# A change to a kernel

A Trainium2 kernel in raw Bass. Each change is traced through the code before it is run; then its result is given, and at the end why.

## The inputs

From the reference program:

~~~python
D_MODEL = 1024
BATCH = 1
SEQ = 512
DEPTH = 1
NSA_HEADS = 8
NSA_KV_GROUPS = 2
NSA_HPG = NSA_HEADS // NSA_KV_GROUPS
NSA_HEAD_DIM = 64
CMP_BLOCK = 32
CMP_STRIDE = 16
CMP_HIDDEN = 256
SLC_BLOCK = 64
SLC_COUNT = 16
WINDOW = 512
Q_BLOCK = 128
ROPE_THETA = 500000.0
ROPE_DIM = NSA_HEAD_DIM // 4
RET_HEADS = 4
RET_HEAD_DIM = 128
RET_CHUNK = 128
RET_ROT_BASE = 10000.0
MLP_HIDDEN = 4 * D_MODEL
NORM_EPS = 1e-6
NEG = -1e30
BIG = 1e30
NSA_Q_W = NSA_HEADS * NSA_HEAD_DIM
NSA_KV_W = NSA_KV_GROUPS * NSA_HEAD_DIM
RET_W = RET_HEADS * RET_HEAD_DIM
IN_SIZES = (NSA_Q_W, NSA_KV_W, NSA_KV_W, NSA_KV_W, NSA_KV_W, NSA_KV_W, NSA_KV_W, 3 * NSA_HEADS,
            RET_W, RET_W, RET_W, RET_W, D_MODEL, D_MODEL)
IN_WIDTH = sum(IN_SIZES)
CHUNK = 64
HEAD_DIM = 64
FOX_HEADS = 8
DSA_HEADS = 8
IDX_HEADS = 8
IDX_DIM = 32
TOPK_MAX = 256
ROPE_FRACTION = 4
D_FF = 2816
N_SUBLAYERS = 3
FOX_WIDTH = FOX_HEADS * HEAD_DIM
DSA_WIDTH = DSA_HEADS * HEAD_DIM
D_IN = sum(IN_SIZES_2)
def setup_inputs(seed=0):
    out = dict(first_inputs(seed))
    for name, value in second_inputs(seed + 1).items():
        if name != "x":
            out[name + "_2"] = value
    return out
def setup_inputs(seed=0):
    import zlib
    import numpy as np
    out = dict(_drawn_inputs(seed))
    spreads = {}
    factors = {'norm_mix': 3.777,
     'cmp_pos_k': 8.0,
     'cmp_pos_v': 3.876,
     'norm_mlp': 3.072,
     'norm_final': 2.802,
     'ada_b_2': 3.493,
     'norm_g_2': 4.241,
     'fox_f_bias_2': 64.0,
     'fox_qk_g_2': 8.0,
     'dsa_qk_g_2': 8.0}
    for name, (base, spread) in spreads.items():
        noise = np.random.default_rng([zlib.crc32(name.encode()), seed]).standard_normal(out[name].shape)
        drawn = base * np.exp(spread * noise) if base else spread * noise
        out[name] = jnp.asarray(drawn.astype(out[name].dtype))
    for name, factor in factors.items():
        out[name] = (out[name] * factor).astype(out[name].dtype)
    return out
~~~

## The kernel

This version passes the check below. Parts that the changes do not touch are left out, as marked.

~~~python
import math
from contextlib import ExitStack
import numpy as np
import concourse.bass as bass
from concourse import mybir
F32 = mybir.dt.float32
F32R = mybir.dt.float32r
I32 = mybir.dt.int32
ALU = mybir.AluOpType
ACT = mybir.ActivationFunctionType
AX = mybir.AxisListType.X
P = 128
S = 512
NT = S // P
# ... lines 15 to 17 left out
SLOTS = 4
# ... lines 19 to 24 left out
W1 = dict(q=0, kc=512, vc=640, ks=768, vs=896, kw=1024, vw=1152, gates=1280, rq=1304, rk=1816, rv=2328, rg=2840,
          ga=3352, gb=4376)
W2 = dict(fq=0, fk=512, fv=1024, ff=1536, dq=1544, dk=2056, dv=2120, iq=2184, ik=2440, iw=2472, ga=2480, gb=3504)
MLP_H = 4096
# ... lines 29 to 40 stand in the diff
    at, n = {}, 0
    for name, count in (("nsa", 10), ("rq", 4), ("cmpk", 4), ("rk", 4), ("cmpv", 4), ("rvg", 8), ("mixb1", 12), ("mixa1", 12), ("out1", 8),
                        ("up0", 16), ("down0", 16), ("up1", 16), ("down1", 16),
                        ("f1up0", 24), ("f1down0", 12), ("f1up1", 20), ("f1down1", 10),
                        ("fox", 8), ("dsa", 11), ("mixa2", 12), ("mixb2", 12), ("out2", 8),
                        ("f2up0", 24), ("f2down0", 12), ("f2up1", 20), ("f2down1", 10)):
        at[name] = n
        n += count
    return at, n
AT, N_SLABS = weight_stream()
def proj_blocks():
    rope = lambda t, i, trig, perm, scale=1.0: ("rope", t, i, trig, perm, scale)
    nsa = [("B", W1["q"] + 128 * b, 256, True, [rope("qT", 2 * b + c, 0, C_PN, 0.125) for c in range(2)]) for b in range(2)]
# ... lines 54 to 56 left out
    rq = [("B", W1["rq"] + 256 * b, 128, False, [rope("rqT", 2 * b + c, 1, C_PR) for c in range(2)]) for b in range(2)]
    rk = [("B", W1["rk"] + 256 * b, 128, False,
# ... lines 59 to 64 left out
    dsa = [("K", W2["dk"], 0, False, [("normrope", "dkT", 0, 3, 0, C_PN), rope("ikT", 0, 1, C_PI)])]
# ... lines 66 to 68 left out
    dsa += [("A", W2["fv"] + 256 * b, 128, ("fv", 256 * b)) for b in range(2)]
    return nsa, rq, rk, rvg, fox, dsa
def plan_projection(blocks):
    chunks, per_block = [], []
    for n, b in enumerate(blocks):
        mine = []
        if b[0] in "BK":
            for c in b[4]:
                if c[0] in ("rope", "norm", "normrope"):
                    mine.append(len(chunks))
                    chunks.append(c)
        per_block.append(mine)
# ... lines 81 to 90 stand in the diff
    with ExitStack() as ctx:
        def sem(name):
            return ctx.enter_context(nc.semaphore(name))
        base = 16512
        used = [base]
        def sb(name, shape, dt=F32, at=None):
            size = int(np.prod(shape[1:])) * 4
            if at is None:
                at = used[0]
                used[0] += (size + 31) // 32 * 32
                assert used[0] <= 229344, used[0]
            return nc.alloc_sbuf_tensor_at(name, list(shape), dt, offset=at)
# ... lines 103 to 115 left out
        rqT, rkT, qT, srg, kvT, rv = (t4(n, a) for n, a in (("rqT", 0), ("rkT", 8), ("qT", 16), ("srg", 24),
# ... lines 117 to 152 left out
        trig = sb("trig", [P, 2, 2, S])
        cst = sb("cst", [P, C_END])
# ... lines 155 to 159 left out
        st = sb("st", [P, 4, S])
        tmp = sb("tmp", [P, 4, S])
        rstd = sb("rstd", [P, S])
        gtil, gsq, gfin = sb("gtil", [P, 8]), sb("gsq", [P, 8]), sb("gfin", [P, 8])
        early, root = sb("early", [P, 8]), sb("root", [P, 6, NT])
        hidrow = rstd[:, :].rearrange("p (v n) -> p v n", v=2)
        narrowT = rstd
        Pb = sb("Pb", [P, 2, S])
        posi = sb("posi", [P, S], I32, used[0])
        PT = sb("PT", [P, 2, S])
        SQ = [Pb[:, 0, :], Pb[:, 1, :], PT[:, 0, :], PT[:, 1, :]]
# ... lines 171 to 189 left out
        BUF = dict(rqT=rqT, rkT=rkT, qT=qT, srg=srg, kvT=kvT, rv=rv, vrow=vrow, fqT=fqT, fkT=fkT, dqT=dqT, fv=fv,
                   iqT=iqT, ikT=ikT, dkT=dkT)
        ps = ctx.enter_context(nc.psum_tensor("ps", [P, 8, S], F32))
        col = lambda c, n=1: cst[:, c:c + n]
# ... lines 194 to 198 left out
        w_landed = [sem(f"w_landed{i}") for i in range(SLOTS)]
        w_hi = sem("w_hi")
        w_split = sem("w_split")
        w_used = sem("w_used")
        ld_x = [sem(f"ld_x{t}") for t in range(NT)]
        ld_rest, ld_misc = sem("ld_rest"), sem("ld_misc")
        x_summed = sem("x_summed")
        ld_cst, ld_rows, ld_pos, ld_dmat, ld_w2 =  (sem(n) for n in ("ld_cst", "ld_rows", "ld_pos",
                                                                          "ld_dmat", "ld_w2"))
        ld_wsm = sem("ld_wsm")
        wsm_hi, wsm_ready = sem("wsm_hi"), sem("wsm_ready")
        x_turned, x_ready = sem("x_turned"), sem("x_ready")
        vec_turned, vec_ready, vec_scaled = sem("vec_turned"), sem("vec_ready"), sem("vec_scaled")
        cond_sig, cond_ready = sem("cond_sig"), sem("cond_ready")
        ada_landed = [sem(f"ada_landed{i}") for i in range(ADA_SLOTS)]
        mod_added, mod_turned, mod_summed = (sem(n) for n in ("mod_added", "mod_turned", "mod_summed"))
        trig_arg, trig_ready = sem("trig_arg"), sem("trig_ready")
        n_add, n_rcp, n_all = sem("n_add"), sem("n_rcp"), sem("n_all")
        lt_sq, lt_add, lt_sum, lt_root, lt_rcp, lt_all = (sem(n) for n in ("lt_sq", "lt_add", "lt_sum", "lt_root", "lt_rcp", "lt_all"))
        gf_sq, root_ready, dn_scaled = sem("gf_sq"), sem("root_ready"), sem("dn_scaled")
        n_sq, n_sum, n_root, n_t, n_hi, h_ready = (sem(n) for n in ("n_sq", "n_sum", "n_root", "n_t", "n_hi", "h_ready"))
        dve = sem("dve_chain")
# ... lines 221 to 226 stand in the diff
            sem(n) for n in ("cm_shift", "cm_blk", "cm_sig", "cm_hid", "cm_turn", "cm_hidT", "cm_out", "cm_done"))
        f_z, f_e, f_l, f_scan, f_copied, f_hi, f_ready = (sem(n) for n in ("f_z", "f_e", "f_l", "f_scan",
                                                                            "f_copied", "f_hi", "f_ready"))
        ix_mm, ix_relu, ix_acc = sem("ix_mm"), sem("ix_relu"), sem("ix_acc")
        mx_ready, ix_sel = sem("mx_ready"), sem("ix_sel")
        dn_done = sem("dn_done")
        up_mm, up_relu, up_t, up_hi, up_ready = (sem(n) for n in ("up_mm", "up_relu", "up_t", "up_hi", "up_ready"))
        ff_g, ff_u, ff_sig, ff_m1, ff_m2, ff_hi, ff_ready = (sem(n) for n in ("ff_g", "ff_u", "ff_sig", "ff_m1", "ff_m2",
                                                                              "ff_hi", "ff_ready"))
        y_turned, y_ready, y_stored = sem("y_turned"), sem("y_ready"), sem("y_stored")
        BL = dict(zip(("nsa", "rq", "rk", "rvg", "fox", "dsa"), proj_blocks()))
        PLAN = {name: plan_projection(b) for name, b in BL.items()}
        G0, P0, R0, SL0 = {}, {}, {}, {}
        g = p = r = sl = 0
        n_out = {"A": 4, "G": 2, "B": 2, "K": 6}
        for name, blocks in BL.items():
# ... lines 243 to 249 left out
        post_event, last_event = {}, {}
# ... lines 251 to 259 left out
        for name in BL:
            for v in range(len(PLAN[name][0])):
                SLOT_FREE[name, v] = slot_event.get(v % 4, -1) + 1
# ... lines 263 to 265 left out
        for name in BL:
            for turn in PLAN[name][1]:
                for kind, v in turn:
                    if kind == "ms":
# ... lines 270 to 275 stand in the diff
        for name, blocks in BL.items():
            g, s = G0[name], AT[name]
            for b in blocks:
                s += {"A": 2, "B": 2, "K": 1, "G": 0}[b[0]]
                for x in range(n_out[b[0]]):
                    if b[0] != "G" and x == {"A": 3, "B": 1, "K": 3}[b[0]]:
# ... lines 282 to 293 left out
        SHIFT = {3: mod[:, 0:8], 4: mod[:, 24:32], 5: mod[:, 48:56]}
# ... lines 295 to 311 left out
        SELECTED = [0, 0, 4, 12, 20, 27, 34, 40, 46, 57, 68, 78, 88, 96, 102, 102, 102, 102, 102]
        at_qk, at_max, at_exp, at_nrm, at_tr, at_pt, at_pv, at_hi, at_done = (
            {ph: sem(f"{ph}_{w}") for ph in ("nsa", "fd")} for w in ("qk", "max", "exp", "nrm", "tr", "pt", "pv", "hi", "done"))
# ... lines 315 to 332 left out
        def _(sp):
            def load(s, src, after=None):
                slot = AT_SLOT(s)
# ... lines 336 to 340 left out
                if len(src.shape) == 4:
                    for g in range(2):
                        dst = raw[:, slot, :].rearrange("p (k g n) -> p k g n", k=src.shape[1], g=2)[:, :, g, :]
                        sp.dma_start(dst, src[:, :, g, :]).then_inc(w_landed[slot], 16)
                    return
                for a in (0, 64):
                    dst = raw[a:a + 64, slot, :]
                    if len(src.shape) == 3:
                        dst = dst.rearrange("p (k n) -> p k n", k=src.shape[1])
# ... lines 350 to 370 left out
            def load_rows(name, w, k0):
                s0 = AT[name]
                K = DOWN_K[name]
# ... lines 374 to 450 left out
        def _(pool):
            def low(s, i=None):
                slot = s % SLOTS
# ... lines 454 to 483 left out
        def _(pe):
# ... lines 485 to 497 left out
            def norm(n):
# ... lines 499 to 515 left out
            def idle(n, count):
# ... lines 517 to 519 left out
                hi, _ = slab(s, 8)
# ... lines 521 to 527 left out
            def spread(n, bank):
                for t in range(NT):
                    mm = pe.matmul(ps[:, bank, t * P:t * P + P], root[:, n, t:t + 1].broadcast_to([P, P]), ident,
# ... lines 531 to 534 left out
                token_sums(LATE[e][7], 6, True, True).then_inc(lt_sum, 1)
            def late_spread(e):
                pe.wait_ge(lt_rcp, e + 1)
                spread(1 + e, 7).then_inc(lt_all, 1)
# ... lines 539 to 550 stand in the diff
                for n in range(len(blocks) + 2):
                    if n < len(blocks):
                        b = blocks[n]
                        if b[0] == "B":
# ... lines 555 to 590 left out
                        elif b[0] == "G":
# ... lines 592 to 597 left out
                            pe.wait_ge(pj_ev, g + 1)
# ... lines 599 to 604 left out
                        else:
# ... lines 606 to 618 left out
                            pe.wait_ge(pj_ev, g)
                            for rowsrc in (dkrow, ikrow):
                                bk = bank(g)
                                for t in range(NT):
                                    mm = pe.transpose(ps[:, bk, t * P:t * P + P], rowsrc[:, t, :], ident)
                                mm.then_inc(pj_mm, 1)
# ... lines 625 to 647 stand in the diff
            def retention():
                def pv(x):
                    h, j = x // NT, x % NT
# ... lines 651 to 653 left out
                    pe.matmul(ps[:, 3 + h % 2, j * P:S], rv[:, j, h * P:h * P + P], tmp[:, x % 4, 0:S - j * P],
                              start=j == 0, stop=j == NT - 1).then_inc(rt_pv, 1)
                pe.wait_ge(pj_dve, PEND["rvg"])
                pe.wait_ge(pj_ev, GEND["rvg"])
# ... lines 658 to 666 left out
                    if x % NT == 2 and 6 <= x:
                        head_sum(x // NT - 1)
            def compress_hidden(kv):
# ... lines 670 to 675 stand in the diff
                    hi, lo = slab(s)
                    for k in range(4):
                        kk = 4 * q + k
# ... lines 679 to 681 left out
            def compress_out():
                pe.wait_ge(cm_hid, 2)
                pe.wait_ge(ld_w2, 32)
                pe.wait_ge(pj_dve, PEND["rvg"])
                for kv in range(2):
                    for hc in range(2):
                        at = (2 * kv + hc) * 64
# ... lines 689 to 743 left out
            def nsa_attention():
# ... lines 745 to 754 left out
                def turn(u, j):
# ... lines 756 to 842 left out
            def fd_attention():
                def score_pair(u, p):
                    kind, i, cc = UNITS2[u]
# ... lines 846 to 863 left out
                def turn(u, j):
# ... lines 865 to 874 left out
                def values(u, j):
                    kind, i, cc = UNITS2[u]
# ... lines 877 to 959 left out
            def up(h):
                s0, u0 = AT[f"up{h}"], 16 * h
                def blocks(i, first=False, before=()):
                    for b in range(2):
                        for q in range(2):
# ... lines 965 to 969 left out
                            for x in range(8):
                                opening = first and h == 0 and b == 0
                                c, k = (x % 2, x // 2) if opening else (x // 4, x % 4)
                                ch, kk = 2 * b + c, 4 * q + k
# ... lines 974 to 986 left out
                turn = lambda b: lambda: turn_modulation(b)
                turns = ({2: {1: turn(0)}, 3: {0: lambda: late_sum(0), 3: lambda: (turn_modulation(1), late_spread(0))}},
# ... lines 989 to 991 left out
            def ffn_up(f, h, hn):
# ... lines 993 to 995 left out
                def blocks(i, first=False, before=()):
# ... lines 997 to 1020 left out
                if f == 0 and h == 0:
                    turn = lambda b: lambda: turn_modulation(b)
                    turns = {0: {3: turn(5)}, 1: {3: turn(6)}, 3: {0: lambda: late_sum(1), 3: turn(7)},
# ... lines 1024 to 1097 left out
        def _(sc):
            def high(s, i=None, per=SLOTS):
                if i is None and s >= N_SLABS:
                    return
                slot = s % SLOTS
# ... lines 1103 to 1122 left out
            def norm(n, late=()):
# ... lines 1124 to 1159 left out
                for m in range(KD):
# ... lines 1161 to 1163 left out
                    if n in SHIFT:
                        sc.activation(hhi[:, m, :], st[:, 2 + m % 2, :], ACT.Identity,
                                      bias=SHIFT[n][:, m:m + 1]).then_inc(n_hi, 1)
                    else:
                        sc.activation(hhi[:, m, :], st[:, 2 + m % 2, :], ACT.Copy).then_inc(n_hi, 1)
            def plain_highs(n, late):
                for m in range(KD):
                    sc.wait_ge(x_ready, X_BEFORE_NORM[n] + m + 1)
                    sc.activation(hhi[:, m, :], xT[:, m, :], ACT.Identity, scale=GAIN[n][:, m:m + 1]).then_inc(n_hi, 1)
                for s in late:
                    high(s)
# ... lines 1175 to 1184 stand in the diff
                        hooks[n]()
                    if n < len(BL[name]):
                        b = BL[name][n]
                        if b[0] == "K":
                            sc.wait_ge(pj_ev, GEND["fox"])
                            sc.activation(ikrow.rearrange("p t (a d) -> p t a d", a=4),
                                          rowS[:, :, 8:40].unsqueeze(2).broadcast_to([P, NT, 4, 32]), ACT.Copy)
                            for t in range(NT):
                                sc.wait_ge(*OUT_DONE[g])
                                sc.activation(dvrow[:, t, :], ps[:, g % 4, 64:128], ACT.Copy)
                                sc.activation(dkrow[:, t, :].rearrange("p (a d) -> p a d", a=2),
                                              ps[:, g % 4, 0:64].unsqueeze(1).broadcast_to([P, 2, 64]), ACT.Copy)\
                                  .then_inc(pj_ev, 1)
                                g += 1
                        for c in (b[4] if b[0] in "BK" else ()):
                            sc.wait_ge(*OUT_DONE[g])
                            o = ps[:, g % 4, :]
                            if c[0] == "copy":
                                sc.activation(BUF[c[1]][:, c[2], :], o, ACT.Copy).then_inc(pj_ev, 1)
# ... lines 1204 to 1209 stand in the diff
                            else:
                                if SLOT_FREE[name, v]:
                                    sc.wait_ge(pj_dve, SLOT_FREE[name, v])
                                scale = c[5] if c[0] == "rope" else 1.0
                                a = sc.activation(st[:, v % 4, :], o, ACT.Copy, scale=scale)
                                if c[0] != "rope":
                                    if msq >= 4:
                                        sc.wait_ge(pj_dve, MS_EVENT[msq - 4] + 1)
# ... lines 1218 to 1223 stand in the diff
                            for t in range(NT):
                                sc.wait_ge(*OUT_DONE[g])
                                sc.activation(BUF[b[3][0]][:, t, b[3][1]:b[3][1] + 256], ps[:, g % 4, 0:256], ACT.Copy)\
                                  .then_inc(pj_ev, 1)
                                g += 1
                        if b[0] == "G":
                            w = b[1]
                            sc.wait_ge(*OUT_DONE[g])
                            sc.activation(narrowT[0:w, :], ps[0:w, g % 4, :], ACT.Copy).then_inc(pj_ev, 1)
                            sc.wait_ge(*OUT_DONE[g + 1])
                            rows_of = ps[:, (g + 1) % 4, 0:NT * w].rearrange("p (t n) -> p t n", t=NT)
                            if b[2] == "gates":
                                sc.activation(gates[:, :, :], rows_of, ACT.Sigmoid).then_inc(pj_ev, 1)
# ... lines 1237 to 1248 stand in the diff
                            s += 1
            def retention_high(h):
                sc.wait_ge(rt_o, h + 1)
                sc.activation(O1["b"][0][:, h, :], rkT[:, h, :], ACT.Copy).then_inc(rt_hi, 1)
            def retention():
                for h in range(4):
                    sc.wait_ge(rt_pv, 4 * h + 4)
                    sc.activation(rkT[:, h, :], ps[:, 3 + h % 2, :], ACT.Copy)
                    sc.activation(SQ[h], ps[:, 3 + h % 2, :], ACT.Square).then_inc(rt_ev, 1)
                    sc.wait_ge(rt_sum, h + 1)
                    sc.activation(SQ[h], ps[:, 3 + h % 2, :], ACT.Sqrt, bias=col(C_EPS)).then_inc(rt_root, 1)
            def shift_dmas(kv):
# ... lines 1261 to 1264 left out
            def nsa_attention():
                def exponentials(u, p):
                    for g in range(2):
                        h = 2 * p + g
                        x = 4 * u + h
                        sc.wait_ge(at_max["nsa"], x + 1)
                        if u >= 3 and h == 0:
                            sc.wait_ge(at_tr["nsa"], TURNS1[u - 2])
                        sc.activation(P3[u % 3][:, h, 0:WIDTH1[u]], ps[:, x % 3, 0:WIDTH1[u]], ACT.Exp, scale=-1.0,
                                      bias=nmax[:, u % 4, h:h + 1], accum_out=ssum[:, u % 4, h:h + 1]).then_inc(at_exp["nsa"], 1)
                def copy_turned(u, j):
                    t, nk = TURNS1[u] + j, min(P, WIDTH1[u])
                    sc.wait_ge(at_tr["nsa"], t + 1)
                    if t >= 4:
                        sc.wait_ge(at_pv["nsa"], t - 3)
                    else:
                        sc.wait_ge(rt_m, t + 1)
                    sc.activation(SQ[t % 4][0:nk, :], ps[0:nk, 3 + t % 2, :], ACT.Copy).then_inc(at_pt["nsa"], 1)
# ... lines 1283 to 1324 left out
            def fd_attention():
                def exponentials(u, p):
                    n = BLOCKS2[u] * P
                    for g in range(2):
# ... lines 1329 to 1333 left out
                        sc.activation(P3[u % 3][:, h, 0:n], ps[:, x % 3, 0:n], ACT.Exp, scale=-1.0,
                                      bias=nmax[:, u % 4, h:h + 1], accum_out=ssum[:, u % 4, h:h + 1]).then_inc(at_exp["fd"], 1)
# ... lines 1336 to 1421 left out
            def ffn_up(f, h):
                u0 = 22 * f + 12 * h
                def chunks(i, units=(0, 0)):
                    at = lambda c, k: i * 2 + (u0 + c + k)
# ... lines 1426 to 1463 left out
            sc.dma_start(cst[:, 0:C_HD128], T["consts"][:, 0:C_HD128]).then_inc(ld_cst, 16)
            for t in range(NT):
                sc.dma_start(xrow[:, t, :], T["x"][0, t * P:(t + 1) * P, :]).then_inc(ld_x[t], 16)
            with nc.allow_non_contiguous_dma(reason="9 narrow columns"):
                sc.dma_start(cst[:, C_MISC:C_END], T["consts"][:, C_MISC:C_END]).then_inc(ld_misc, 16)
            vectors = [(V_MIX, T["norm_mix"][0]), (V_MLP, T["norm_mlp"][0]), (V_FINAL, T["norm_final"]),
                       (V_G2, T["norm_g_2"][0].rearrange("s d -> (s d)")), (V_C, T["c_2"][0]), (V_ADAB, T["ada_b_2"][0])]
            for at, v in vectors:
                n = v.shape[0] // P
                sc.dma_start(rows[at:at + n, 0:P], v.rearrange("(r p) -> r p", p=P)).then_inc(ld_rows, 16)
            for at, v in ((V2_PEK, T["cmp_pos_k"][0]), (V2_PEV, T["cmp_pos_v"][0])):
                sc.dma_start(rows[at:at + CMP_S, P:2 * P], v.rearrange("(s l) d -> s (l d)", l=2)).then_inc(ld_rows, 16)
            for at, v in ((V2_FQ, T["fox_qk_g_2"][0]), (V2_DQ, T["dsa_qk_g_2"][0])):
                for half in range(2):
                    sc.dma_start(rows[at:at + 2, P + 64 * half:P + 64 * half + 64], v).then_inc(ld_rows, 16)
            sc.dma_start(foxb[:, :], T["fox_f_bias_2"][0].rearrange("(h a) -> h a", a=1)).then_inc(ld_rows, 16)
            sc.dma_start(posi[:, :], T["positions"].broadcast_to([P, S])).then_inc(ld_pos, 16)
            sc.dma_start(cst[:, C_HD128:C_MISC], T["consts"][:, C_HD128:C_MISC]).then_inc(ld_rest, 16)
# ... lines 1482 to 1494 left out
                        sc.wait_ge(mod_added, u - ADA_SLOTS + 1)
                    sc.dma_start(ada_slot(u), ada[k * P:(k + 1) * P, b * D:(b + 1) * D])\
                      .then_inc(ada_landed[u % ADA_SLOTS], 16)
# ... lines 1498 to 1504 stand in the diff
                    high(AT[name] + SLOTS + q)
                sc.wait_ge(w_used, AT[name] + 4)
                sc.activation(hidrow[0:62, kv, :], ps[0:62, 0, 0:256], ACT.Sigmoid).then_inc(cm_sig, 1)
            projection("nsa", {2: lambda: [sines((tb, 0)) for tb in range(2)]})
            sc.wait_ge(pj_dve, PEND["nsa"])
            sc.wait_ge(pj_ev, GEND["nsa"])
            shift_dmas(0)
            projection("rq")
# ... lines 1513 to 1515 left out
            projection("rk")
# ... lines 1517 to 1523 left out
            sc.wait_ge(pj_ev, GEND["nsa"])
# ... lines 1525 to 1561 left out
        def _(v_):
            ve = v_
            chain = [0]
            def link(ins):
                chain[0] += 1
                ins.then_inc(dve, 1)
                ve.wait_ge(dve, chain[0])
# ... lines 1569 to 1572 left out
            def norm(n):
# ... lines 1574 to 1600 left out
            def add_squares(n, m):
# ... lines 1602 to 1605 left out
                ve.tensor_tensor(SQUARES[m], SQUARES[m - 1], SQUARES[m], ALU.add).then_inc(n_add, 1)
# ... lines 1607 to 1610 left out
            def late_add(e, m):
# ... lines 1612 to 1614 left out
                ve.tensor_tensor(LATE[e][m], LATE[e][m - 1], LATE[e][m], ALU.add).then_inc(lt_add, 1)
            def late_root(e):
                if e == 0:
                    ve.wait_ge(lt_sum, 1)
                    link(ve.tensor_scalar(root[:, 1, :], ps[:, 6, 0:NT], col(C_EPS), None, ALU.add))
                else:
                    ve.wait_ge(lt_root, 1)
                ve.reciprocal(root[:, 1 + e, :], root[:, 1 + e, :]).then_inc(lt_rcp, 1)
# ... lines 1623 to 1627 left out
            def trig_tables(b):
                ve.wait_ge(ld_pos, 16 * (b + 1))
                ve.wait_ge(ld_misc, 16)
# ... lines 1631 to 1636 stand in the diff
                for tb in range(2):
                    link(ve.tensor_scalar(ang, posf, col(C_INV + 2 * b + tb), None, ALU.mult))
                    for f in range(2):
                        r = trig[:, tb, f, :]
                        link(ve.tensor_scalar(k, ang, 1 / (2 * math.pi), 0.25 if f == 0 else 0.0, ALU.mult, ALU.add))
                        link(ve.tensor_scalar(k, k, MAGIC, MAGIC, ALU.add, ALU.subtract))
                        link(ve.scalar_tensor_tensor(out=r, in0=k, scalar=-c1, in1=ang, op0=ALU.mult, op1=ALU.add))
                        link(ve.scalar_tensor_tensor(out=r, in0=k, scalar=-c2, in1=r, op0=ALU.mult, op1=ALU.add))
                        link(ve.scalar_tensor_tensor(out=r, in0=k, scalar=-c3, in1=r, op0=ALU.mult, op1=ALU.add))
                        link(ve.tensor_scalar(r, r, math.pi / 2 if f == 0 else 0.0, 3.1415925, ALU.add, ALU.min))
                        ve.tensor_scalar(r, r, -3.1415925, None, ALU.max).then_inc(trig_arg, 1)
            def projection(name, table_base, hooks={}):
# ... lines 1649 to 1668 stand in the diff
                            r = SQ[root % 4]
                            ve.wait_ge(pj_root, root + 1)
                            link(ve.reciprocal(r, r))
                            dst = BUF[c[1]][:, c[2], :] if c[0] == "norm" else st[:, v % 4, :]
                            gc = QKG[c[3]]
                            ve.scalar_tensor_tensor(out=dst, in0=st[:, v % 4, :], scalar=vec2[:, gc:gc + 1], in1=r,
# ... lines 1675 to 1692 stand in the diff
                x = 0
                for h in range(4):
                    for j in range(NT):
# ... lines 1696 to 1699 left out
                        ve.tensor_tensor(tmp[:, x % 4, 0:n], ps[:, x % 3, 0:n], dmat[:, h, 0:n], ALU.mult).then_inc(rt_sd, 1)
                        x += 1
                retention_root(0)
            def retention_root(h):
                ve.wait_ge(rt_root, h + 1)
                ve.reciprocal(SQ[h], SQ[h]).then_inc(rt_rcp, 1)
            def compress_blocks(kv):
                ve.wait_ge(cm_shift, 64 * (kv + 1))
# ... lines 1708 to 1719 left out
            def compress_hidden(kv):
                ve.wait_ge(cm_sig, kv + 1)
                ve.tensor_tensor(hidrow[0:62, kv, :], ps[0:62, 0, 0:256], hidrow[0:62, kv, :], ALU.mult).then_inc(cm_hid, 1)
# ... lines 1723 to 1801 left out
            def fd_attention():
                def maxima(u, p):
                    for g in range(2):
# ... lines 1805 to 1808 left out
                        kind, i, cc = UNITS2[u]
# ... lines 1810 to 1839 left out
                for r in range(n + 2):
                    if r >= 4 and r % 2 == 0:
                        outputs(r // 2 - 2)
                    half = (SELECTED[r] + SELECTED[r + 1]) // 2
# ... lines 1844 to 1880 left out
            def index_sums(u):
# ... lines 1882 to 1885 left out
                for a, h in enumerate(heads):
# ... lines 1887 to 1889 left out
                    else:
                        ve.wait_ge(ix_acc, SUMS[u] + a)
                        ins = ve.scalar_tensor_tensor(out=w, in0=r, scalar=iw, in1=w, op0=ALU.mult, op1=ALU.add)
# ... lines 1893 to 1926 left out
            def modulation(start, end):
                for u in range(start, end):
# ... lines 1929 to 1935 left out
                    else:
                        ve.wait_ge(mod_added, u)
                        ins = ve.scalar_tensor_tensor(out=total, in0=w, scalar=c, in1=total, op0=ALU.mult, op1=ALU.add)
# ... lines 1939 to 1957 left out
            def up(h):
                counts, unit = ((MOD_UP0, 0), (MOD_UP1, 32))[h]
                sums = ({8: 0, 15: 1}, {2: 2, 6: 3, 15: 4})[h]
                for n in range(16):
                    c, at = n % 4, 16 * h + n + 1
# ... lines 1963 to 1979 left out
            def ffn_up(f, h):
                u0 = 22 * f + 12 * h
                def chunks(i, first=False):
                    at = lambda c: i * 2 + (u0 + c + 1)
# ... lines 1984 to 2074 left out
            norm(5)
            ffn(1, mod[:, 64:72])
def constants():
    c = np.zeros((P, C_END), np.float32)
    r = np.arange(P)
    c[:, C_ID:C_ID + P] = np.eye(P)
# ... lines 2081 to 2094 stand in the diff
        t = i * P + r
        end = 16 * np.arange(N_CMP) + 31
        c[:, C_CMP + 32 * i:C_CMP + 32 * i + N_CMP] = np.where(end[None, :] <= t[:, None], 0.0, NEG)
        c[:, C_AV + i] = t >= 31
    f32 = np.float32
    def inverse(base, rot):
        return np.exp(f32(-math.log(base)) * np.arange(rot // 2, dtype=f32) * f32(2.0) / f32(rot))
    def inverse2(rot):
        return (500000.0 ** (-np.arange(0, rot, 2, dtype=f32) / f32(rot)).astype(np.float64)).astype(f32)
    for n, (inv, width) in enumerate(((inverse(500000.0, 16), 64), (inverse(10000.0, 128), 128), (inverse2(16), 64),
                                      (inverse2(8), 32))):
        half = len(inv)
# ... lines 2107 to 2134 left out
~~~

## The check

Each version is built for the chip and then run in the instruction-level simulator with its race detector on. The run must end, and the outputs must be finite and agree with the reference within bounds. A version can fail by a data race, a semaphore race, a deadlock, NaN or inf, wrong values, a read of memory that it has not written, or a refusal by the build. The simulator fills memory that was never written with NaN and refuses most reads of bytes that still belong to an earlier tile.

## Change 1, to the kernel above

~~~diff
--- before.py
+++ after.py
@@ -29,12 +29,15 @@
 FFN_H = 2816
 N_CMP = (S - 32) // 16 + 1
 CMP_S = 16
-C_ID, C_MEAN, C_HD128, C_HD64, C_PN, C_PR, C_PI, C_CAUSAL, C_ADM, C_CMP, C_MISC = [i * P for i in range(11)]
+C_ID, C_MEAN, C_HD128, C_HD64, C_CAUSAL, C_ADM, C_CMP, C_MISC = [i * P for i in range(8)]
 C_AV = C_MISC
 C_INV = C_MISC + NT
 C_EPS = C_INV + 4
 C_EPS2 = C_EPS + 1
-C_END = C_EPS2 + 1
+C_SIGN = C_EPS2 + 1
+C_END = C_SIGN + 3
+C_PN, C_PR, C_PI = range(3)
+ROTATED = {C_PN: (64, 16), C_PR: (128, 128), C_PI: (32, 8)}
 V_MIX, V_MLP, V_FINAL, V_G2, V_C, V_ADAB = 0, 8, 16, 24, 48, 56
 V2_PEK, V2_PEV, V2_FQ, V2_FK, V2_DQ, V2_DK, V2_N = 0, 16, 32, 33, 34, 35, 36
 def weight_stream():
@@ -81,10 +84,10 @@
     turns = []
     for n in range(len(blocks) + 2):
         now = []
+        if 0 <= n - 1 < len(blocks):
+            now += [("perm" if chunks[v][0] == "rope" else "ms", v) for v in per_block[n - 1]]
         if 0 <= n - 2 < len(blocks):
             now += [("perm", v) for v in per_block[n - 2] if chunks[v][0] == "normrope"]
-        if 0 <= n - 1 < len(blocks):
-            now += [("perm" if chunks[v][0] == "rope" else "ms", v) for v in per_block[n - 1]]
         turns.append(now)
     return chunks, turns
 def mix_kernel(nc, T, out):
@@ -221,6 +224,8 @@
         act = sem("act_chain")
         pj_mm, pj_ev, pj_post, pj_root, pj_dve, pj_silu = (sem(n) for n in ("pj_mm", "pj_ev", "pj_post", "pj_root",
                                                                              "pj_dve", "pj_silu"))
+        rot_clear, pj_cos = sem("rot_clear"), sem("pj_cos")
+        rot_landed = [sem(f"rot_landed{i}") for i in range(6)]
         rt_qk, rt_sd, rt_pv, rt_ev, rt_sum, rt_root, rt_rcp, rt_m, rt_o, rt_hi, rt_done = (
             sem(n) for n in ("rt_qk", "rt_sd", "rt_pv", "rt_ev", "rt_sum", "rt_root", "rt_rcp", "rt_m", "rt_o", "rt_hi", "rt_done"))
         cm_shift, cm_blk, cm_sig, cm_hid, cm_turn, cm_hidT, cm_out, cm_done = (
@@ -270,6 +275,36 @@
                         n_ms[name, v] = len(MS_EVENT)
                         MS_EVENT[len(MS_EVENT)] = post_event[name, kind, v]
         post_ms = lambda name, v: n_ms[name, v]
+        ROT_SLOT, ROT_LANDED, ROT_FREE = {}, {}, {}
+        landed, taken, ropes = {}, {}, {}
+        for name in BL:
+            ring = [SQ[0], SQ[1], SQ[2], SQ[3]] if name in ("nsa", "rq", "rk") else [tmp[:, 0, :], tmp[:, 1, :]]
+            kind_of = "sq" if len(ring) == 4 else "tmp"
+            for turn in PLAN[name][1]:
+                for kind, v in turn:
+                    if kind == "perm":
+                        c = PLAN[name][0][v]
+                        slot = ropes.get(kind_of, 0) % len(ring)
+                        ropes[kind_of] = ropes.get(kind_of, 0) + 1
+                        at = slot if kind_of == "sq" else 4 + slot
+                        width, rot = ROTATED[c[4] if c[0] == "rope" else c[5]]
+                        landed[at] = landed.get(at, 0) + 16 * 2 * (P // width)
+                        ROT_SLOT[name, v] = (at, ring[slot])
+                        ROT_LANDED[name, v] = landed[at]
+                        ROT_FREE[name, v] = taken.get(at, 0)
+                        taken[at] = post_event[name, "perm", v] + 1
+        COS, COS_OF, COS_END = {}, {}, {}
+        n_cos = 0
+        for name, blocks in BL.items():
+            g, v = G0[name], 0
+            for b in blocks:
+                for c, ch in enumerate(b[4] if b[0] in "BK" else ()):
+                    if ch[0] == "rope":
+                        n_cos += 1
+                        COS[g + n_out[b[0]] - len(b[4]) + c] = COS_OF[name, v] = n_cos
+                    v += ch[0] in ("rope", "norm", "normrope")
+                g += n_out[b[0]]
+            COS_END[name] = n_cos
         N_ROW_DMAS = 13
         OUT_DONE = {}
         mm = 0
@@ -539,12 +574,13 @@
             def projection(name, hn):
                 chunks, turns = PLAN[name]
                 s, g = AT[name], G0[name]
-                p, v = P0[name], 0
                 out_of = []
                 blocks = BL[name]
                 def bank(x):
                     if x >= 4:
                         pe.wait_ge(pj_ev, x - 3)
+                    if x - 4 in COS:
+                        pe.wait_ge(pj_cos, COS[x - 4])
                     if name in after_compress and x < G0[name] + 4 and x % 4 == 0:
                         pe.wait_ge(cm_hid, after_compress[name])
                     return x % 4
@@ -625,23 +661,13 @@
                                 out_of.append(g)
                                 g += 1
                     for kind, v in turns[n]:
-                        c = chunks[v]
-                        if p >= 4:
-                            pe.wait_ge(pj_dve, p - 3)
                         if kind == "ms":
                             pe.wait_ge(pj_ev, out_of[v] + 1)
                             m = post_ms(name, v)
-                            pe.matmul(ps[:, 4 + p % 4, :], cst[:, C_HD64:C_HD64 + P], SQ[m % 4], start=True, stop=True)\
+                            if m >= 4:
+                                pe.wait_ge(pj_root, m - 3)
+                            pe.matmul(ps[:, 4 + m % 4, :], cst[:, C_HD64:C_HD64 + P], SQ[m % 4], start=True, stop=True)\
                               .then_inc(pj_post, 1)
-                        else:
-                            if c[0] == "rope":
-                                pe.wait_ge(pj_ev, out_of[v] + 1)
-                            else:
-                                pe.wait_ge(pj_dve, post_event[name, "ms", v] + 1)
-                            perm = c[4] if c[0] == "rope" else c[5]
-                            pe.matmul(ps[:, 4 + p % 4, :], cst[:, perm:perm + P], st[:, v % 4, :], start=True, stop=True)\
-                              .then_inc(pj_post, 1)
-                        p += 1
             def head_sum(h):
                 pe.wait_ge(rt_ev, h + 1)
                 pe.matmul(ps[:, 3 + h % 2, :], cst[:, C_HD128:C_HD128 + P], SQ[h], start=True, stop=True).then_inc(rt_sum, 1)
@@ -670,6 +696,7 @@
                 name = ("cmpk", "cmpv")[kv]
                 pe.wait_ge(cm_blk, kv + 1)
                 pe.wait_ge(pj_ev, GEND[("rq", "rk")[kv]])
+                pe.wait_ge(pj_cos, COS_END[("rq", "rk")[kv]])
                 for q in range(4):
                     s = AT[name] + q
                     pe.wait_ge(w_split, s + 1)
@@ -1175,10 +1202,21 @@
             def late_squares(e, m0, m1):
                 for m in range(m0, m1):
                     sc.activation(LATE[e][m], xT[:, m, :], ACT.Square).then_inc(lt_sq, 1)
+            def fetch_halves(name, v, kind):
+                width, rot = ROTATED[kind]
+                at, dst = ROT_SLOT[name, v]
+                sc.wait_ge(rot_clear, 1)
+                if ROT_FREE[name, v]:
+                    sc.wait_ge(pj_dve, ROT_FREE[name, v])
+                for h in range(P // width):
+                    for a, b in ((0, rot // 2), (rot // 2, 0)):
+                        r0 = h * width
+                        sc.dma_start(dst[r0 + a:r0 + a + rot // 2], st[r0 + b:r0 + b + rot // 2, v % 4, :])\
+                          .then_inc(rot_landed[at], 16)
             def projection(name, hooks={}):
                 chunks, turns = PLAN[name]
                 s = AT[name]
-                g, v, x, root, silu, p = G0[name], 0, 0, R0[name], SL0[name], P0[name]
+                g, v, root, silu = G0[name], 0, R0[name], SL0[name]
                 msq = R0[name]
                 for n in range(len(BL[name]) + 2):
                     if n in hooks:
@@ -1204,6 +1242,8 @@
                             elif c[0] == "silu":
                                 if silu - 2 >= SL0[name]:
                                     sc.wait_ge(pj_silu, silu - 1)
+                                elif silu == SL0[name]:
+                                    sc.wait_ge(pj_dve, P0[name])
                                 sc.activation(Pb[:, silu % 2, :], o, ACT.Copy)
                                 sc.activation(PT[:, silu % 2, :], o, ACT.Sigmoid).then_inc(pj_ev, 1)
                                 silu += 1
@@ -1218,6 +1258,9 @@
                                     a = sc.activation(SQ[msq % 4], o, ACT.Square)
                                     msq += 1
                                 a.then_inc(pj_ev, 1)
+                                if c[0] == "rope":
+                                    sc.wait_ge(pj_ev, g + 1)
+                                    fetch_halves(name, v, c[4])
                                 v += 1
                             g += 1
                         if b[0] == "A":
@@ -1237,12 +1280,15 @@
                             else:
                                 sc.activation(rowS[:, :, :], rows_of, ACT.Copy).then_inc(pj_ev, 1)
                             g += 2
-                    for kind, _ in turns[n]:
+                    for kind, u in turns[n]:
                         if kind == "ms":
-                            sc.wait_ge(pj_post, p + 1)
-                            sc.activation(SQ[root % 4], ps[:, 4 + p % 4, :], ACT.Sqrt, bias=col(C_EPS)).then_inc(pj_root, 1)
+                            m = post_ms(name, u)
+                            sc.wait_ge(pj_post, m + 1)
+                            sc.activation(SQ[root % 4], ps[:, 4 + m % 4, :], ACT.Sqrt, bias=col(C_EPS)).then_inc(pj_root, 1)
                             root += 1
-                        p += 1
+                        elif chunks[u][0] == "normrope":
+                            sc.wait_ge(pj_dve, post_event[name, "ms", u] + 1)
+                            fetch_halves(name, u, chunks[u][5])
                     if n < len(BL[name]):
                         for _ in range({"A": 2, "B": 2, "K": 1, "G": 0}[BL[name][n][0]]):
                             high(s + SLOTS)
@@ -1498,7 +1544,9 @@
             def sines(table):
                 for f in range(2):
                     sc.wait_ge(trig_arg, 4 * table[1] + 2 * table[0] + f + 1)
-                    sc.activation(trig[:, table[0], f, :], trig[:, table[0], f, :], ACT.Sin).then_inc(trig_ready, 1)
+                    kind = C_PN if table[0] == 0 else (C_PR, C_PI)[table[1]]
+                    sc.activation(trig[:, table[0], f, :], trig[:, table[0], f, :], ACT.Sin,
+                                  scale=col(C_SIGN + kind) if f else 1.0).then_inc(trig_ready, 1)
             def compress_sigmoids(kv):
                 name = ("cmpk", "cmpv")[kv]
                 for q in range(4):
@@ -1631,6 +1679,9 @@
                 if b == 1:
                     ve.wait_ge(ff_ready, 12)
                 link(ve.tensor_copy(posf, posi[:, :]))
+                if b == 0:
+                    ve.memset(Pb[:, :, :], 0.0)
+                    ve.memset(PT[:, :, :], 0.0).then_inc(rot_clear, 1)
                 c1, c2 = 6.28125, 1.934051513671875e-03
                 c3 = 2 * math.pi - c1 - c2
                 ang, k = tmp[:, 0, :], tmp[:, 1, :]
@@ -1649,20 +1700,19 @@
                 chunks, turns = PLAN[name]
                 p, root, silu = P0[name], R0[name], SL0[name]
                 g = G0[name]
-                first_perm = [True]
+                def rotate(v):
+                    c = chunks[v]
+                    at, r = ROT_SLOT[name, v]
+                    tb = c[3] if c[0] == "rope" else c[4]
+                    dst = BUF[c[1]][:, c[2], :]
+                    if c[0] == "normrope":
+                        link(ve.tensor_tensor(dst, st[:, v % 4, :], trig[:, tb, 0, :], ALU.mult))
+                    ve.wait_ge(rot_landed[at], ROT_LANDED[name, v])
+                    link(ve.tensor_tensor(r, r, trig[:, tb, 1, :], ALU.mult))
+                    ve.tensor_tensor(dst, dst, r, ALU.add).then_inc(pj_dve, 1)
                 for n in range(len(BL[name]) + 2):
                     if n in hooks:
                         hooks[n]()
-                    if n < len(BL[name]):
-                        b = BL[name][n]
-                        if b[0] == "B":
-                            for c in range(2):
-                                if b[4][c][0] == "silu":
-                                    ve.wait_ge(pj_ev, g + c + 1)
-                                    ve.tensor_tensor(srg[:, b[4][c][2], :], Pb[:, silu % 2, :], PT[:, silu % 2, :],
-                                                     ALU.mult).then_inc(pj_silu, 1)
-                                    silu += 1
-                        g += n_out[b[0]]
                     for kind, v in turns[n]:
                         c = chunks[v]
                         if kind == "ms":
@@ -1675,18 +1725,28 @@
                                                     op0=ALU.mult, op1=ALU.mult).then_inc(pj_dve, 1)
                             root += 1
                         else:
-                            if first_perm[0]:
+                            if c[0] == "normrope":
+                                ve.wait_ge(pj_dve, post_event[name, "ms", v] + 1)
+                            else:
+                                ve.wait_ge(pj_cos, COS_OF[name, v])
+                            rotate(v)
+                        p += 1
+                    if n < len(BL[name]):
+                        b = BL[name][n]
+                        for c, ch in enumerate(b[4] if b[0] in "BK" else ()):
+                            x = g + n_out[b[0]] - len(b[4]) + c
+                            if ch[0] == "silu":
+                                ve.wait_ge(pj_ev, x + 1)
+                                ve.tensor_tensor(srg[:, ch[2], :], Pb[:, silu % 2, :], PT[:, silu % 2, :],
+                                                 ALU.mult).then_inc(pj_silu, 1)
+                                silu += 1
+                            elif ch[0] == "rope":
                                 ve.wait_ge(trig_ready, table_base + 4)
-                                first_perm[0] = False
-                            tb = c[3] if c[0] == "rope" else c[4]
-                            ve.wait_ge(pj_post, p + 1)
-                            if p >= 1:
-                                ve.wait_ge(pj_dve, p)
-                            link(ve.tensor_tensor(tmp[:, 0, :], st[:, v % 4, :], trig[:, tb, 0, :], ALU.mult))
-                            link(ve.tensor_tensor(tmp[:, 1, :], ps[:, 4 + p % 4, :], trig[:, tb, 1, :], ALU.mult))
-                            ve.tensor_tensor(BUF[c[1]][:, c[2], :], tmp[:, 0, :], tmp[:, 1, :], ALU.add)\
-                              .then_inc(pj_dve, 1)
-                        p += 1
+                                ve.wait_ge(pj_ev, x + 1)
+                                ve.scalar_tensor_tensor(out=BUF[ch[1]][:, ch[2], :], in0=ps[:, x % 4, :],
+                                                        scalar=ch[5], in1=trig[:, ch[3], 0, :],
+                                                        op0=ALU.mult, op1=ALU.mult).then_inc(pj_cos, 1)
+                        g += n_out[b[0]]
             def retention():
                 ve.wait_ge(pj_silu, 4)
                 ve.wait_ge(ld_dmat, 16)
@@ -2081,14 +2141,8 @@
     c[:, C_MEAN:C_MEAN + P] = 1.0 / D
     c[:, C_HD128:C_HD128 + P] = 1.0 / 128
     c[:, C_HD64:C_HD64 + P] = (r[:, None] // 64 == r[None, :] // 64) / 64.0
-    for at, width, rot in ((C_PN, 64, 16), (C_PR, 128, 128), (C_PI, 32, 8)):
-        half = rot // 2
-        for m in range(P):
-            d = m % width
-            if d < half:
-                c[m + half, at + m] = -1.0
-            elif d < rot:
-                c[m - half, at + m] = 1.0
+    for kind, (width, rot) in ROTATED.items():
+        c[:, C_SIGN + kind] = np.where(r % width < rot // 2, -1.0, 1.0)
     c[:, C_CAUSAL:C_CAUSAL + P] = np.where(r[None, :] <= r[:, None], 0.0, NEG)
     c[:, C_ADM:C_ADM + P] = np.where(r[None, :] // 64 <= r[:, None] // 64, 0.0, NEG)
     for i in range(NT):
~~~

### Trace

1. The diff, in order.
 - Constants: the permutation columns become a sign column per kind, and `C_PN, C_PR, C_PI` become 0..2.
 - `plan_projection`: within a turn, the "ms" and rope entries now precede the normrope "perm" entries.
 - Semaphores: `rot_clear`, `pj_cos` and six `rot_landed` are added.
 - Tables: `ROT_SLOT`, `ROT_LANDED`, `ROT_FREE`, `COS`, `COS_OF` and `COS_END` are built.
 - PE: `bank` also waits on `pj_cos`; permutation matmuls go; ms matmuls use bank 4 + m % 4; `compress_hidden` waits on `pj_cos`.
 - ACT: `fetch_halves` issues DMAs from `st` into `SQ` or `tmp`; the first silu waits on `pj_dve`; turns fetch for normrope; the sines carry a sign.
 - DVE: `Pb` and `PT` are cleared; the cosine product is read from PSUM; `rotate` finishes the rope.

2. Rotation arithmetic. The old matrix gave out[d] = -x[d+half] for d < half and x[d-half] above it. `fetch_halves` moves `st[r0 + b : ...]` to `dst[r0 + a : ...]` with (a,b) = (0,half) and (half,0), and `C_SIGN` is -1 for `r % width < rot // 2`. The sine is odd, so `scale=col(C_SIGN + kind)` puts the sign into the table. Table 0 is C_PN; table 1 is C_PR, then C_PI. This agrees with the old result.

3. Are rows outside the rotated part defined? `ve.memset(Pb...)` and `ve.memset(PT...)` fill the SQ ring with zeros, and `rot_clear` comes from the later memset. The fetches wait for it. `posi` is placed at `used[0]` just before `PT` is allocated, so it shares `PT[:, 0, :]`; its copy is linked before the memset, and the second table waits for `ld_pos` at 32. Where `posf` lives is on lines left out. The `tmp` ring was written by the trig code and by later steps before "dsa", so it is likely finite.

4. Semaphore counts for one fetch. Width 64 gives 2 heads × 2 DMAs × 16 = 64, and the table adds 16·2·(128//64) = 64. Width 128 gives 32, width 32 gives 128. A slot's next batch waits `ROT_FREE`, an event that follows the wait for the full earlier total, so no partial sum of a later batch can meet an earlier wait. The Trainium skill states that only the full increment means the data landed, and the full total is what is awaited.

5. The first trips of "nsa". ACT at n=0 and n=1 evicts v=0..3 and fetches into SQ 0..3 with `ROT_FREE` 0. DVE at n=0 stops at `ve.wait_ge(trig_ready, table_base + 4)`. PE block 2 wants bank 0 and waits `pj_cos` for output 0. Can this lock? The ACT hook at n=2 runs the sines before block 2's `OUT_DONE` wait, so `trig_ready` reaches 4, the cosine runs and PE goes on. In turn 1 DVE rotates v=0,1, which were fetched at n=0. At n=2 ACT's v=4 needs slot 0 of `st`, freed by the rotation of v=0 in DVE turn 1, which precedes DVE's block work at n=2. For the plain ropes of "nsa" the chain closes.

6. Silu and PSUM. The first silu waits `pj_dve` at `P0[name]`, after all SQ ropes of "rk". An ms matmul m ≥ 4 waits `pj_root` at m-3, which is the Sqrt read of m-4, the previous holder of its bank. `pj_post` now counts ms only and ACT and DVE index by ms. The cosine's reads of banks 0..3 are guarded in `bank` by `COS[x - 4]`. Nothing open.

7. Now normrope, which exists in "dsa": the printed first block is `("K", W2["dk"], 0, False, [("normrope", "dkT", ...), rope("ikT", ...)])`, so v=0 is normrope and v=1 rope, both in block 0. The slab count 11 is 1 for K, 4 for the two A blocks, and 6 for three B blocks; dq (512 columns) and iq (256 columns) fill three B blocks of two chunks each. Their lines are left out, but the widths fix them: v=2,3 in block 1, v=4,5 in block 2, v=6,7 in block 3.

8. When does v=0 finish? `plan_projection` puts its ms in turn 1 and its perm in turn 2, since it uses `per_block[n - 2]`. On ACT, the fetch for it is in `elif chunks[u][0] == "normrope": ... fetch_halves(name, u, chunks[u][5])`, inside `for kind, u in turns[n]` with n=2.

9. What precedes that on the ACT queue? At n=2 the loop first evicts block 2: v=4 goes to `st[:, 0, :]`, and before it `if SLOT_FREE[name, v]: sc.wait_ge(pj_dve, SLOT_FREE[name, v])`. `SLOT_FREE` is `slot_event.get(v % 4, -1) + 1`, the last event on slot 0; v=0 holds that slot until its perm, as `st[:, 0, :]` is the source of its rotation. So ACT waits for DVE to count v=0's perm.

10. Can DVE count it? `rotate(0)` runs `ve.wait_ge(rot_landed[at], ROT_LANDED[name, v])` before the add that increments `pj_dve`. Those increments come only from the DMAs of `fetch_halves` for v=0, which sit behind the blocked ACT wait on the same queue. ACT waits for DVE, DVE waits for DMAs that ACT has not issued. The cycle closes.

11. Did the old code have another route? There the perm was a PE matmul, issued after block 2's matmuls, needing only `pj_dve` of the ms from turn 1; the normrope perms led turn 2, so DVE counted v=0 before needing any ACT work of that turn. That route is gone. The new order adds a second cycle if block 1 is dq: DVE's ms of v=2 waits `pj_root`, which ACT raises only after its block 2 evictions, and that ms now stands before the perm of v=0.

12. Forecast. The values look right and the slot handshakes for the plain ropes of "nsa" close. The normrope path in "dsa" should stop with ACT at the `SLOT_FREE` wait for v=4 and DVE at a wait on ACT, on every schedule. The doubt is the unprinted block order and the lines filling `slot_event`; a block without chunks between them would be needed to escape. A hang is expected.

Verdict before the run: it deadlocks (chance of passing: 10 in 100).

### Result

The version deadlocked.

~~~text
DeadlockException: Deadlock detected!
simulate(): machine quiescent with 13 timeline(s) still parked — deadlock:
  Core 0: ACT waits for DVE, DVE waits for ACT.
  The program has branches, so an instruction said to be still to come may never run.
  Core 0: ACT is stuck at I-12067 (Activation, kernel.py:1254): pj_dve (Sem160) is 25 and must be >= 28. DVE I-14751 (TensorScalarPtr, kernel.py:1724) would add 1, but comes 1 instruction after I-14749, where DVE is stuck; 10 more instructions would add to it.
  Core 0: DVE is stuck at I-14749 (Reciprocal, kernel.py:1721): pj_root (Sem159) is 9 and must be >= 10. ACT I-12076 (Activation, kernel.py:1287) would add 1, but comes 5 instructions after I-12067, wher
~~~

## Trying a fix

Steps 9 to 11 found it. ACT's wait for `pj_dve` 28 is `SLOT_FREE` of v=4; DVE, at 25, stands at v=2's `pj_root` 10, step 11's second cycle. Fetches must precede evictions, normrope perms precede ms, and plain-rope perms come first, matching ACT's fetch order through the two-slot ring.

~~~diff
--- before.py
+++ after.py
@@ -86,7 +86,9 @@
         now = []
         if 0 <= n - 1 < len(blocks):
-            now += [("perm" if chunks[v][0] == "rope" else "ms", v) for v in per_block[n - 1]]
+            now += [("perm", v) for v in per_block[n - 1] if chunks[v][0] == "rope"]
         if 0 <= n - 2 < len(blocks):
             now += [("perm", v) for v in per_block[n - 2] if chunks[v][0] == "normrope"]
+        if 0 <= n - 1 < len(blocks):
+            now += [("ms", v) for v in per_block[n - 1] if chunks[v][0] != "rope"]
         turns.append(now)
     return chunks, turns
@@ -1222,4 +1224,8 @@
                     if n in hooks:
                         hooks[n]()
+                    for kind, u in turns[n]:
+                        if kind == "perm" and chunks[u][0] == "normrope":
+                            sc.wait_ge(pj_dve, post_event[name, "ms", u] + 1)
+                            fetch_halves(name, u, chunks[u][5])
                     if n < len(BL[name]):
                         b = BL[name][n]
@@ -1287,7 +1293,4 @@
                             sc.activation(SQ[root % 4], ps[:, 4 + m % 4, :], ACT.Sqrt, bias=col(C_EPS)).then_inc(pj_root, 1)
                             root += 1
-                        elif chunks[u][0] == "normrope":
-                            sc.wait_ge(pj_dve, post_event[name, "ms", u] + 1)
-                            fetch_halves(name, u, chunks[u][5])
                     if n < len(BL[name]):
                         for _ in range({"A": 2, "B": 2, "K": 1, "G": 0}[BL[name][n][0]]):
~~~

At n=2 ACT fetches v=0 after its ms, and DVE rotates it before needing another root. The ring order becomes v=1, 0, 2, 3, 6, 7, 4, 5 on both engines, so the fetch of v=6 waits only for v=2, and that of v=4 for v=6. The event tables likely follow the turns. The remaining risk is a later fault, such as a race on `tmp` or on a `BUF` row now written earlier, that the hang hid. Chance of passing: 77 in 100.

The patched version passed the check.

The run confirms that the hang is gone and that no race or wrong value followed; the patched version was not run on a chip. The patch cures the fault. It gives up the change's placing of ms ahead of normrope perms, and ACT's evictions of a block now stand behind the fetches' waits. No hunk was tested alone. "waits only for v=2" holds for the ring slot: that fetch also waits for `rot_clear` and `pj_ev`. The ring order from v=2 on rests on left-out block lines.

## Why change 1 failed

The rule is that of an in-order queue: whatever frees a slot may stand neither behind the wait for that slot, as the fetch did on ACT, nor behind a wait that only work queued after it can meet, as the perm of v=0 did on DVE behind the wait for v=2's root. Before the change the perm was a PE matmul, so it needed nothing from ACT in that turn, and the normrope perms led DVE's turn.

Either the new plan order or the moved fetch alone would still lock (not run).

A chip would hang too: the Trainium skill's PSUM page calls the ScalarE and VectorE queues strict FIFO, so neither engine can pass its wait.

The trace in hindsight. Steps 9 and 11 decide it and hold: the first for ACT's wait, the second for DVE's. The cycle of step 10 is real in the code but was not the one reported, since DVE stopped earlier, before `rotate(0)`; the patched version has neither cycle. Steps 7 and 11 rested on the left-out `dsa` block lines; the message's counts agree with dq as block 1, which settles the doubt about the block order enough for this failure.

To carry over. When a step moves from one engine's queue to DMAs issued by another, or a turn's entries are reordered, check on each in-order queue that whatever frees a ring slot is queued neither behind the wait for that slot nor behind a wait that only work after the slot wait can meet, and that slots are handed out in the order in which the queue fetches into them.
